# A change to a kernel

A Trainium2 kernel in Tile. Each change is traced through the code before it is run; then its result is given, and at the end why.

## The inputs

From the reference program:

~~~python
D_MODEL = 1024
BATCH = 1
SEQ = 512
DEPTH = 1
CONV_WIDTH = D_MODEL // 2
CONV_KERNEL = 31
N_HEADS = 8
HEAD_DIM = 64
ATT_WIDTH = N_HEADS * HEAD_DIM
N_BRANCH = 2
D_FF = -(-8 * D_MODEL // (3 * 256)) * 256
IN_COLS = 2 * CONV_WIDTH + 3 * ATT_WIDTH + N_BRANCH * D_MODEL
Q_BLOCK = 128
EPS = 1e-6
RET_HEADS = 8
RET_HEAD_DIM = 64
RET_WIDTH = RET_HEADS * RET_HEAD_DIM
RET_CHUNK = 128
MLA_HEADS = 8
MLA_NOPE_DIM = 64
MLA_ROPE_DIM = 32
MLA_V_DIM = 64
MLA_Q_RANK = 256
MLA_KV_RANK = 128
MLA_WIDTH = MLA_HEADS * MLA_V_DIM
MIX_WIDTH = RET_WIDTH + MLA_WIDTH
IN_WIDTH = 4 * RET_WIDTH + MLA_Q_RANK + MLA_KV_RANK + MLA_ROPE_DIM
D_FF_2 = 2816
CONV_WIDTH_2 = 3
ROPE_BASE = 10000.0
_drawn_inputs = setup_inputs
def setup_inputs(seed=0):
    out = dict(first_inputs(seed))
    for name, value in second_inputs(seed + 1).items():
        if name != "x":
            out[name + "_2"] = value
    return out
def setup_inputs(seed=0):
    import zlib
    import numpy as np
    out = dict(_drawn_inputs(seed))
    spreads = {}
    factors = {'pre_mix_g': 3.869,
     'post_mix_g': 3.693,
     'pre_ffn_g': 3.872,
     'post_ffn_g': 5.016,
     'conv_b': 4.258,
     'conv_ln_g': 6.907,
     'conv_ln_b': 7.653,
     'attn_norm_w_2': 3.933,
     'ret_gn_w_2': 8.0,
     'mla_q_norm_w_2': 8.0,
     'mla_kv_norm_w_2': 8.0,
     'ffn_norm_w_2': 13.995,
     'conv_b_2': 27.351,
     'final_norm_w_2': 8.355}
    for name, (base, spread) in spreads.items():
        noise = np.random.default_rng([zlib.crc32(name.encode()), seed]).standard_normal(out[name].shape)
        drawn = base * np.exp(spread * noise) if base else spread * noise
        out[name] = __import__('jax').numpy.asarray(drawn.astype(out[name].dtype))
    for name, factor in factors.items():
        out[name] = (out[name] * factor).astype(out[name].dtype)
    return out
~~~

## The kernel

This version passes the check below. Parts that the changes do not touch are left out, as marked.

~~~python
from contextlib import ExitStack
import numpy as np
import concourse.bass as bass
import concourse.tile as tile
from concourse import mybir
F32 = mybir.dt.float32
F32R = mybir.dt.float32r
BF16 = mybir.dt.bfloat16
I32 = mybir.dt.int32
AF = mybir.ActivationFunctionType
ALU = mybir.AluOpType
AX = mybir.AxisListType
PSUM = bass.MemoryType.PSUM
D = 1024
S = 512
KB = 8
NT = 4
NH = 8
DFF = 2816
NF = DFF // 128
TAPS = 31
EPS = 1e-6
NEG = -1e30
PI = float(np.float32(np.pi))
TWO_PI = 2.0 * np.pi
INV_FREQ = [float.fromhex(t) for t in """
# ... lines 27 to 35 left out
VEC = (
# ... lines 37 to 41 left out
VOFF = {}
NVEC = 0
# ... lines 44 to 46 left out
ROWS = ("post_mix_g", "ga1", "post_ffn_g", "ga2", "final_norm_w_2")
C_ID, C_STRICT, C_CAUSAL, C_KDEC, C_QDEC, C_FREQ = 0, 128, 256, 384, 416, 448
NCONST = 480
ORDER = (
# ... lines 51 to 54 left out
STICK_FILL = (
# ... lines 56 to 58 left out
WIN_OF = {"q": 8, "k": 12}
ORDER += [("win", 8), ("win", 12)]
for _f in STICK_FILL:
    ORDER += [(n, m) if n == "gate" else ("win", WIN_OF[n] + m) for n, m in _f]
for _p in range(4):
    ORDER += [("gate", 2 * _p), ("gate", 2 * _p + 1), ("cout", _p), ("aout", _p)]
# ... lines 65 to 69 left out
for _g in (1, 0, 2):
    ORDER += [("win2", 4 * _g + i) for i in range(4)]
ORDER += [("rg", 0), ("rg", 1), ("uq", 0), ("uq", 1), ("ukv", 0), ("rg", 2), ("rg", 3)]
ORDER += [("wo2", k) for k in range(8)]
for _m in range(NF):
    ORDER += [("up", _m), ("up", NF + _m)]
ORDER += [("down", k) for k in range(NF)]
AOFF = (0, 512, 896, 1152)
AGRP = ((0,), (1,), (2, 3))
NST = 2
def build(tc, nc, a, stop=None):
    stacks = []
    def pool(name, bufs=1, side="left", **kw):
        s = ExitStack()
        p = s.enter_context(tc.tile_pool(name=name, bufs=bufs, side=side, reuse_waits="tile", **kw))
        stacks.append(s)
        return p, s
    def close(*ss):
        for s in ss:
            s.close()
    def finish():
        for s in reversed(stacks):
            s.close()
    def dumpit(name, ap):
        if name in a:
            nc.sync.dma_start(out=a[name], in_=ap)
# ... lines 96 to 101 left out
    def pt():
        ps_t = psT.tile([128, 512], F32, tag="t", name="ps_t")
        return ps_t
    def pp():
        ps_p = psP.tile([128, 512], F32, tag="p", name="ps_p")
        return ps_p
    vec = const.tile([128, NVEC], F32)
    cst = const.tile([128, NCONST], F32)
    identb = const.tile([128, 128], BF16)
    strictb = const.tile([128, 128], BF16)
    causalb = const.tile([128, 128], BF16)
    ones = const.tile([128, 128], F32)
    mhalf = const.tile([128, 8], F32)
    eps1k = const.tile([128, 1], F32)
    zero = const.tile([128, 1], F32)
    halfpi = const.tile([128, 1], F32)
    cact = const.tile([128, 8], F32)
    adab1 = const.tile([128, 48], F32)
    modA = const.tile([128, 2, 8], F32)
    modB = const.tile([128, 2, 8], F32)
    an32 = const.tile([128, 16], F32)
    lat = const.tile([128, 3], F32)
    cos2 = const.tile([128, NT, 64], F32)
    sin2 = const.tile([128, NT, 64], F32)
    cosp = const.tile([128, NT, 32], F32)
    sinp = const.tile([128, NT, 32], F32)
    hh = hpool.tile([128, KB, S], F32R)
    hl = hpool.tile([128, KB, S], F32R)
    ident = cst[:, C_ID:C_ID + 128]
    def vcol(name, i):
        o = VOFF[name] + i
        return vec[:, o:o + 1]
    class W:
        nxt = 0
        got = 0
        ready = {}
        count = 0
        pool_lo = staticmethod(lambda n: True)
    def emit_slab():
        key = ORDER[W.nxt]
        W.nxt += 1
        src = a["w_" + key[0]][key[1]]
        n = src.shape[1]
        w_st = ring.tile([128, 1024], F32, tag="st", bufs=NST, name="w_st")
        w_hi = ring.tile([128, 1024], F32R, tag="hi", bufs=4, name="w_hi")
        w_lo = ring.tile([128, 1024], F32R, tag="lo", bufs=4, name="w_lo")
        nc.sync.dma_start(out=w_st[:, :n], in_=src)
        nc.scalar.copy(w_hi[:, :n], w_st[:, :n])
        W.count += 1
        lo_of(w_lo[:, :n], w_st[:, :n], w_hi[:, :n], nc.gpsimd if W.pool_lo(W.count) else nc.vector)
        W.ready[key] = (w_hi, w_lo)
    def prefetch(n):
        while W.nxt < min(len(ORDER), W.got + n):
            emit_slab()
    def slab(key, ahead=2):
        assert ORDER[W.got] == key, (ORDER[W.got], key)
        W.got += 1
        if W.nxt < W.got:
            emit_slab()
        prefetch(ahead)
        return W.ready.pop(key)
    def mm3(out, lh, ll, rh, rl, start, stop):
        nc.tensor.matmul(out=out, lhsT=lh, rhs=rh, start=start, stop=False)
        nc.tensor.matmul(out=out, lhsT=lh, rhs=rl, start=False, stop=False)
        nc.tensor.matmul(out=out, lhsT=ll, rhs=rh, start=False, stop=stop)
    def lo_of(out, src, hi, eng=None):
        (eng or nc.vector).tensor_tensor(out=out, in0=src, in1=hi.bitcast(F32), op=ALU.subtract)
    def mtile(ps, w, rh, rl, nk, width, c0=0, t0=0, t1=S):
        wh, wl = w
        for k in range(nk):
            c = k * width + c0
            mm3(
                ps[:, t0:t1], wh[:, c:c + 128], wl[:, c:c + 128],
                rh[:, k, t0:t1], rl[:, k, t0:t1], k == 0, k == nk - 1,
            )
    def transposes(ps, srcs):
        for j, s in enumerate(srcs):
            r = s.shape[1]
            nc.tensor.transpose(out=ps[:r, j * 128:(j + 1) * 128], in_=s, identity=ident)
    def rstd(ss0, ss1, n_eps):
        q = sm.tile([128, 1], F32, tag="q", name="q")
        if ss1 is None:
            nc.vector.tensor_tensor(out=q, in0=ss0, in1=n_eps, op=ALU.add)
        else:
            nc.vector.scalar_tensor_tensor(
                out=q, in0=ss0, scalar=ss1, in1=n_eps, op0=ALU.add, op1=ALU.add
            )
        r = sm.tile([128, 1], F32, tag="r", name="r")
        nc.gpsimd.tensor_tensor(out=r, in0=q, in1=mhalf[:, 0:1], op=ALU.pow)
        return r
    def sumsq(src, jp):
        ss = sm.tile([128, 1], F32, tag="ss", name="ss")
        junk = jp.tile([128, 1024], BF16, tag="junk", name="junk", bufs=1)
        n = src.shape[1]
        nc.scalar.activation(out=junk[:, :n], in_=src, func=AF.Square, accum_out=ss)
        return ss
    def norm_of(x_t, jp, xn):
        r = rstd(sumsq(x_t, jp), None, eps1k)
        nc.vector.tensor_scalar(out=xn, in0=x_t, scalar1=r, scalar2=None, op0=ALU.mult)
    def evac_h(ps, kb, t0, n, sc, bi, ep):
        dh = hh[:, kb, t0:t0 + n]
        dl = hl[:, kb, t0:t0 + n]
        if bi is None:
            nc.scalar.activation(out=dh, in_=ps, func=AF.Identity, scale=sc)
            nc.vector.scalar_tensor_tensor(
                out=dl, in0=ps, scalar=sc, in1=dh.bitcast(F32), op0=ALU.mult, op1=ALU.subtract
            )
        else:
            nc.scalar.activation(out=dh, in_=ps, func=AF.Identity, scale=sc, bias=bi)
            hf = ep.tile([128, 512], F32, tag="hf", name="hf", bufs=2)
            nc.vector.tensor_scalar(
                out=hf[:, :n], in0=ps, scalar1=sc, scalar2=bi, op0=ALU.mult, op1=ALU.add
            )
            lo_of(dl, hf[:, :n], dh, nc.gpsimd)
    def to_h(xns, t0, scale, bias, ep):
        n = len(xns) * 128
        for kb in range(KB):
            ps = pt()
            transposes(ps, [xn[:, kb * 128:(kb + 1) * 128] for xn in xns])
            evac_h(ps[:, :n], kb, t0, n, scale(kb), bias(kb) if bias else None, ep)
    def gemm_tok(keys, operand, ncols, resident, seg=1):
        halves = (ncols + 511) // 512
        w = ncols // halves
        banks = {}
        for tt in range(NT):
            for hf in range(halves):
                banks[tt, hf] = (pt if tt == 0 and halves == 2 else pp)()
        nk = len(keys)
        ws = {}
        def run(ks, tts, hfs=range(halves)):
            for kk in ks:
                wh, wl = ws[kk]
                for j in range(seg):
                    rh, rl = operand(kk * seg + j)
                    for tt in tts:
                        hs = slice(tt * 128, tt * 128 + 128)
                        for hf in hfs:
                            c = j * ncols + hf * w
                            mm3(
                                banks[tt, hf][:, :w], rh[:, hs], rl[:, hs], wh[:, c:c + w], wl[:, c:c + w],
                                kk == 0 and j == 0, kk == nk - 1 and j == seg - 1,
                            )
        for kk in range(nk - resident):
            ws[kk] = slab(keys[kk])
            run([kk], range(NT))
        tail = range(nk - resident, nk)
        for kk in tail:
            ws[kk] = slab(keys[kk], 2 if kk < nk - 1 else 0)
        for tt in range(NT):
            for hf in range(halves):
                run(tail, (tt,), (hf,))
            if tt == NT - 1:
                prefetch(2)
            yield tt, banks
    def h_operand(k):
        return hh[:, k, :], hl[:, k, :]
    def update(banks, tt, x_in, x_out, grow, bp):
        if grow is None:
            for hf in range(2):
                cs = slice(512 * hf, 512 * hf + 512)
                nc.vector.tensor_tensor(out=x_out[:, cs], in0=banks[tt, hf], in1=x_in[:, cs], op=ALU.add)
            return
        r = rstd(sumsq(banks[tt, 0], bp), sumsq(banks[tt, 1], bp), eps1k)
        for hf in range(2):
            cs = slice(512 * hf, 512 * hf + 512)
            y = bp.tile([128, 512], F32, tag="y", name="y", bufs=2)
            nc.vector.scalar_tensor_tensor(
                out=y, in0=banks[tt, hf], scalar=r, in1=grow[:, cs], op0=ALU.mult, op1=ALU.mult
            )
            (nc.vector if hf == 0 else nc.gpsimd).tensor_tensor(
                out=x_out[:, cs], in0=x_in[:, cs], in1=y, op=ALU.add
            )
    def boundary(gen, x_in, x_out, grow, scale, bias, bp, after=None):
        xns = []
        for tt, banks in gen:
# ... lines 277 to 280 left out
            xn = bp.tile([128, D], F32, tag="xn", name="xn", bufs=3)
# ... lines 282 to 286 left out
    class ADA:
        pool, tag, bufs = ring, "st", NST
    def ada_acc(chunk, ap_):
        accs = []
        for hf in range(2):
            ad = ADA.pool.tile([128, 4, 256], F32, tag=ADA.tag, bufs=ADA.bufs, name="ad")
            nc.sync.dma_start(out=ad, in_=a["ada"][chunk][:, 4 * hf:4 * hf + 4, :])
            accs.append((ad, ap_.tile([128, 256], F32, tag=f"acc{hf}", name="acc", bufs=1)))
        for b in range(4):
            for hf, (ad, acc) in enumerate(accs):
                sc = cact[:, 4 * hf + b:4 * hf + b + 1]
                if b == 0:
                    nc.vector.tensor_scalar(out=acc, in0=ad[:, b, :], scalar1=sc, scalar2=None, op0=ALU.mult)
                else:
                    nc.vector.scalar_tensor_tensor(
                        out=acc, in0=ad[:, b, :], scalar=sc, in1=acc, op0=ALU.mult, op1=ALU.add
# ... lines 303 to 308 left out
        ps = pt()
# ... lines 310 to 321 left out
    def ga_row(i, grow, ap_, q, gp=None):
        cs = slice(q * 256, (q + 1) * 256)
        gr = (gp or ap_).tile([128, 2, 256], F32, tag="gr", name="gr", bufs=1)
        for j in range(2):
# ... lines 326 to 329 left out
        ps = pt()
# ... lines 331 to 342 left out
    cacc = endp.tile([128, 4, S], F32)
    of = endp.tile([128, 4, S], F32)
    gat = endp.tile([128, 8, S], F32)
# ... lines 346 to 348 left out
    xs = xin.tile([128, NT, D], F32)
    pos = xin.tile([128, NT], I32)
    for tt in range(NT):
        (nc.scalar if tt % 2 else nc.sync).dma_start(out=xs[:, tt, :], in_=a["x"][tt * 128:(tt + 1) * 128, :])
    nc.gpsimd.dma_start(out=cst, in_=a["const"])
    nc.gpsimd.dma_start(out=pos, in_=a["positions"])
    nc.scalar.activation(out=cact, in_=vec[:, 0:8], func=AF.Silu)
    for _n in ("pre_mix_g", "pre_ffn_g"):
        _o = VOFF[_n]
# ... lines 358 to 378 left out
    def rotary():
        posf = xin.tile([128, NT], F32)
        ang = xin.tile([128, NT, 32], F32)
        rn = xin.tile([128, NT, 32], F32)
# ... lines 383 to 403 left out
        nc.vector.tensor_scalar(out=ang, in0=ang, scalar1=PI, scalar2=-PI, op0=ALU.min, op1=ALU.max)
        nc.scalar.activation(out=sin2[:, :, 32:64], in_=ang, func=AF.Sin)
        nc.scalar.activation(out=rn, in_=ang, func=AF.Abs)
        nc.scalar.activation(out=cos2[:, :, 0:32], in_=rn, func=AF.Sin, scale=-1.0, bias=halfpi)
        nc.vector.tensor_copy(cos2[:, :, 32:64], cos2[:, :, 0:32])
        nc.vector.tensor_scalar(
# ... lines 410 to 414 left out
        nc.vector.tensor_copy(sinp[:, :, 16:32], sin2[:, :, 32:64:2])
    glu_ps = [pp() for _ in range(6)]
    ADA.pool, ADA.tag, ADA.bufs = adp, "ad", 6
    for kb in range(KB):
        ada_cols(0, kb, "pre_mix_g", accp)
        ps = pt()
        transposes(ps, [xs[:, tt, kb * 128:(kb + 1) * 128] for tt in range(NT)])
        evac_h(ps, kb, 0, S, modA[:, 0, kb:kb + 1], modB[:, 0, kb:kb + 1], adp)
        wh, wl = slab(("glu", kb))
        for j in range(6):
            mm3(
                glu_ps[j], wh[:, j * 128:(j + 1) * 128], wl[:, j * 128:(j + 1) * 128],
                hh[:, kb, :], hl[:, kb, :], kb == 0, kb == KB - 1,
            )
    ADA.pool, ADA.tag, ADA.bufs = ring, "st", NST
    rotary()
    close(adp_s, xin_s)
    dumpit("d_h", hh.bitcast(F32))
    vpool, v_s = pool("vpool")
    v1 = vpool.tile([128, NT, NH, 128], F32R)
    cpool, c_s = pool("cpool")
    upad = cpool.tile([128, 4, TAPS - 1 + S], F32)
# ... lines 437 to 440 left out
    def glu_evac(m, val, gate):
        sg = etmp.tile([128, S], F32, tag="sg", name="sg")
        nc.scalar.activation(out=sg, in_=gate, func=AF.Sigmoid)
        nc.vector.tensor_tensor(out=upad[:, m, TAPS - 1:], in0=sg, in1=val, op=ALU.mult)
    def conv_all():
        for m0 in (0, 2):
            for j in range(TAPS):
                for m in (m0, m0 + 1):
                    if j == 0:
# ... lines 450 to 452 left out
                        )
                    else:
                        nc.vector.scalar_tensor_tensor(
                            out=cacc[:, m, :], in0=upad[:, m, j:j + S], scalar=vcol("conv_w", 4 * j + m),
                            in1=cacc[:, m, :], op0=ALU.mult, op1=ALU.add,
                        )
                if j % 3 == 2:
                    yield
        for tt in range(NT):
            ps = pt()
            transposes(ps, [cacc[:, m, tt * 128:(tt + 1) * 128] for m in range(4)])
            st = sm.tile([128, 6], F32, tag="bst", name="st")
            mv = sm.tile([128, 2], F32, tag="bmv", name="mv")
            nc.vector.bn_stats(out=st, in_=ps)
            nc.vector.bn_aggr(out=mv, in_=st)
            q = sm.tile([128, 1], F32, tag="q", name="q")
            nc.vector.tensor_scalar(out=q, in0=mv[:, 1:2], scalar1=EPS, scalar2=None, op0=ALU.add)
            r = sm.tile([128, 1], F32, tag="r", name="r")
            nc.gpsimd.tensor_tensor(out=r, in0=q, in1=mhalf[:, 0:1], op=ALU.pow)
            nc.vector.tensor_scalar(
                out=upad[:, tt, TAPS - 1:], in0=ps, scalar1=mv[:, 0:1], scalar2=r, op0=ALU.subtract, op1=ALU.mult
            )
            yield
        for m in range(4):
            ps = pt()
            transposes(ps, [upad[:, tt, TAPS - 1 + m * 128:TAPS - 1 + (m + 1) * 128] for tt in range(NT)])
            s = etmp.tile([128, S], F32, tag="sg", name="s")
            nc.scalar.activation(
                out=s, in_=ps, func=AF.Sigmoid, scale=vcol("conv_ln_g", m), bias=vcol("conv_ln_b", m)
            )
            nc.vector.tensor_scalar(
                out=cacc[:, m, :], in0=ps, scalar1=vcol("conv_ln_g", m), scalar2=vcol("conv_ln_b", m),
                op0=ALU.mult, op1=ALU.add,
            )
            nc.gpsimd.tensor_tensor(out=cacc[:, m, :], in0=cacc[:, m, :], in1=s, op=ALU.mult)
            yield
    for m in range(3):
        glu_evac(m, glu_ps[m], glu_ps[3 + m])
    val = pp()
    mtile(val, slab(("win", 3)), hh, hl, KB, 128)
    gate = pp()
    mtile(gate, slab(("win", 7)), hh, hl, KB, 128)
    glu_evac(3, val, gate)
    conv = conv_all()
    def step(g, n=1):
        for _ in range(n):
            next(g, None)
    def evac_v(ps, vt):
        src = (ps if len(ps.shape) == 3 else ps.rearrange("p (h e) -> p h e", e=64))
        nc.scalar.copy(vt[:, :, 0:64], src)
        lo_of(vt[:, :, 64:128], src, vt[:, :, 0:64])
# ... lines 504 to 507 left out
    def halves_of(b):
        return slice(64 * b, 64 * b + 64), slice(64 - 64 * b, 128 - 64 * b)
    def evac_stat(ps, p):
        t = []
        for b in range(2):
            st = p.tile([128, S], F32R, tag=f"st{b}", name=f"st{b}")
            o, z = halves_of(b)
            nc.scalar.copy(st[o], ps[o])
            lo_of(st[z], ps[o], st[o])
            t.append(st)
        return t
    def evac_mov(ps, p):
        t = []
        ml = p.tile([128, S], F32R, tag="ml", name="ml")
        for b in range(2):
            mt = p.tile([128, S], F32R, tag=f"mv{b}", name=f"mv{b}")
            o, z = halves_of(b)
            nc.scalar.copy(mt[o], ps[o])
            nc.scalar.copy(mt[z], ps[o])
            lo_of(ml[o], ps[o], mt[o])
            t.append(mt)
        return t, ml
    def a_tiles(p):
        ah, al = {}, {}
        for g, n in enumerate((512, 384, 384)):
            ah[g] = p.tile([128, n], F32R, tag=f"ah{g}", name="ah", bufs=2)
            al[g] = p.tile([128, n], F32R, tag=f"al{g}", name="al", bufs=2)
        return ah, al
    def a_slice(at, kb, c0, n):
        g = min(kb, 2)
        c = (256 if kb == 3 else 0) + c0
        return at[g][:, c:c + n]
    def a_transposes(blocks, p):
        ah, al = a_tiles(p)
        for g, grp in enumerate(AGRP):
            ps = pt()
            srcs = [blocks[i][:, kb * 128:(kb + 1) * 128] for kb in grp for i in range(kb, NT)]
            transposes(ps, srcs)
            n = 128 * len(srcs)
            nc.scalar.copy(ah[g][:, :n], ps[:, :n])
            lo_of(al[g][:, :n], ps[:, :n], ah[g][:, :n])
        return ah, al
    def av(vt, h, at, bank=pt):
        ps = bank()
        for kb in range(NT):
            n = S - kb * 128
            for j in range(2):
                nc.tensor.matmul(
                    out=ps[:, kb * 128:S], lhsT=vt(kb, h), rhs=a_slice(at[j], kb, 0, n),
                    start=(kb == 0 and j == 0), stop=(kb == NT - 1 and j == 1),
                )
        return ps
    def combine(ps, h, dst, p):
        o, z = halves_of(h % 2)
        part = p.tile([128, S], F32, tag="part", name="part", bufs=1)
        nc.scalar.copy(part[o], ps[z])
        nc.vector.tensor_tensor(out=dst[o], in0=ps[o], in1=part[o], op=ALU.add)
    def stick_head(h):
        p, b = divmod(h, 2)
        o, _ = halves_of(b)
        qs, ks, kl = qk[p]
        blocks = []
        for i in range(NT):
            n = (i + 1) * 128
            qb = slice(i * 128, n)
            z = pp()
            nc.tensor.matmul(out=z[:, :n], lhsT=qs[b][:, qb], rhs=ks[b][:, :n], start=True, stop=False)
            nc.tensor.matmul(out=z[:, :n], lhsT=qs[b][o, qb], rhs=kl[o, :n], start=False, stop=False)
            nc.tensor.matmul(out=z[:, qb], lhsT=identb, rhs=strictb, start=False, stop=True)
            sp = apool.tile([128, n], F32, tag=f"sp{i}", name="sp")
            kp = apool.tile([128, S], F32, tag="kp", name="kp")
            nc.scalar.activation(out=kp[:, :n], in_=z[:, :n], func=AF.Sigmoid, scale=-0.125)
            nc.scalar.activation(out=sp, in_=z[:, :n], func=AF.Sigmoid, scale=0.125)
            nc.vector.tensor_tensor_scan(
                out=kp[:, :n][:, ::-1], data0=kp[:, :n][:, ::-1], data1=zero.broadcast_to([128, n]),
                initial=1.0, op0=ALU.mult, op1=ALU.add,
            )
            (nc.gpsimd if h < 6 else nc.vector).tensor_tensor(
                out=sp[:, 0:n - 1], in0=sp[:, 0:n - 1], in1=kp[:, 1:n], op=ALU.mult
            )
            blocks.append(sp)
        yield
        at = a_transposes(blocks, apool)
        yield
        combine(av(lambda kb, h: v1[:, kb, h, :], h, at), h, of[:, p, :], apool)
        yield
    def pipeline(heads, order, between):
        n = len(heads)
        for t in range(n + len(order) - 1):
            for s in order:
                if 0 <= t - s < n:
                    next(heads[t - s])
            between(t)
    def gate_tile(m):
        g = pp()
        mtile(g, slab(("gate", m)), hh, hl, KB, 128)
        return g
    qk = {}
    def qk_tile(n, p):
        ps = pp()
        mtile(ps, slab(("win", WIN_OF[n] + p)), hh, hl, KB, 128)
        if n == "q":
            qk[p] = (evac_stat(ps, qkp),)
        else:
            qk[p] += evac_mov(ps, qkp)
    def stick_between(t):
        for n, m in STICK_FILL[t] if t < len(STICK_FILL) else ():
            if n == "gate":
                g = gate_tile(m)
                nc.scalar.activation(out=gat[:, m - 8, :], in_=g, func=AF.Sigmoid)
            else:
                qk_tile(n, m)
            step(conv, 3)
        if t >= 5:
            ada_cols(1, t - 5, "pre_ffn_g", accp)
# ... lines 623 to 627 left out
    close(a_s, qk_s, e_s, c_s, v_s)
    W.pool_lo = lambda n: False
    mpool, m_s = pool("mpool", side="right")
    mh = mpool.tile([128, KB, S], F32R)
    ml_ = mpool.tile([128, KB, S], F32R)
    spl, spl_s = pool("spl")
    u2h = spl.tile([128, 4, S], F32R)
    u2l = spl.tile([128, 4, S], F32R)
    oh = spl.tile([128, 4, S], F32R)
    ol = spl.tile([128, 4, S], F32R)
    mtmp, mt_s = pool("mtmp", 4)
    grow_p, _gs = pool("growp", side="right")
    ADA.pool, ADA.tag, ADA.bufs = mtmp, "ad", 2
    grow1 = grow_p.tile([128, D], F32)
    for p in range(4):
        gs = []
        for j in range(2):
            g = gate_tile(2 * p + j)
            sg = endp.tile([128, S], F32, tag="sg", name="sg", bufs=2) if p == 0 else mtmp.tile(
                [128, S], F32, tag="sg", name="sg"
            )
            nc.scalar.activation(out=sg, in_=g, func=AF.Sigmoid)
            gs.append(sg)
        if p == 0:
            for m in range(4):
                nc.scalar.copy(u2h[:, m, :], cacc[:, m, :])
                lo_of(u2l[:, m, :], cacc[:, m, :], u2h[:, m, :])
                nc.scalar.copy(oh[:, m, :], of[:, m, :])
                lo_of(ol[:, m, :], of[:, m, :], oh[:, m, :])
        cw = slab(("cout", p))
        for j in range(2):
            yc = pp()
            mtile(yc, cw, u2h, u2l, 4, 256, c0=128 * j)
            nc.vector.tensor_tensor(out=gs[j], in0=gs[j], in1=yc, op=ALU.mult)
        aw = slab(("aout", p))
        for j in range(2):
            m = 2 * p + j
            ya = pp()
            mtile(ya, aw, oh, ol, 4, 256, c0=128 * j)
            nc.vector.tensor_tensor(out=gat[:, m, :], in0=gat[:, m, :], in1=ya, op=ALU.mult)
            nc.gpsimd.tensor_tensor(out=gs[j], in0=gs[j], in1=gat[:, m, :], op=ALU.add)
            nc.scalar.copy(mh[:, m, :], gs[j])
            lo_of(ml_[:, m, :], gs[j], mh[:, m, :])
        for kb in ((5, 6), (7,), (), ())[p]:
            ada_cols(1, kb, "pre_ffn_g", accp)
        for q in ((0,), (1, 2), (3,), ())[p]:
            ga_row(0, grow1, accp, q, mtmp)
    dumpit("d_m", mh.bitcast(F32))
    ADA.pool, ADA.tag, ADA.bufs = ring, "st", NST
    close(mt_s, spl_s, endp_s)
    xpool, x_s = pool("xp")
    x1 = xpool.tile([128, NT, D], F32)
    nc.sync.dma_start(out=x1, in_=a["x"].rearrange("(t p) d -> p t d", p=128))
    bp, bp_s = pool("bp1")
    gen = gemm_tok([("wo", k) for k in range(8)], lambda k: (mh[:, k, :], ml_[:, k, :]), D, 4)
    x1t = lambda tt: x1[:, tt, :]
    boundary(
        gen, x1t, x1t, grow1, lambda kb: modA[:, 1, kb:kb + 1], lambda kb: modB[:, 1, kb:kb + 1], bp
    )
    dumpit("d_x1", x1)
    dumpit("d_h2", hh.bitcast(F32))
    close(bp_s, _gs, m_s)
    if stop == "wo":
        return finish()
    def ffn_in(tag, evac, extra=None, split=None):
        first = []
        for m in range(2):
            first.append((pp(), slab((tag, m)), pp(), slab((tag, NF + m), 2 - m)))
        for t0 in (0, 256):
            for g, wg, u, wu in first:
                mtile(g, wg, hh, hl, KB, 128, 0, t0, t0 + 256)
                mtile(u, wu, hh, hl, KB, 128, 0, t0, t0 + 256)
        for m, (g, _, u, _) in enumerate(first):
            evac(m, g, u)
        for m in range(2, NF):
            if extra:
                extra(m)
            if m >= NF - 4:
                split(m - NF + 4)
            g = pp()
            mtile(g, slab((tag, m)), hh, hl, KB, 128)
            u = pp()
            mtile(u, slab((tag, NF + m)), hh, hl, KB, 128)
            evac(m, g, u)
    def g_operand(gf, gp):
        made = {}
        def get(k):
            if k not in made:
                gh = gp.tile([128, S], F32R, tag="gh", name="gh", bufs=6)
                gl = gp.tile([128, S], F32R, tag="gl", name="gl", bufs=6)
                nc.scalar.copy(gh, gf[:, k, :])
                lo_of(gl, gf[:, k, :], gh)
                made[k] = (gh, gl)
            return made[k]
        return get
    gpool, g_s = pool("gpool")
    gf = gpool.tile([128, NF, S], F32)
    grow2 = gpool.tile([128, D], F32)
    g1 = g_operand(gf, gpool)
    ftmp, f_s = pool("ftmp", 2)
    def evac1(m, g, u):
        sg = ftmp.tile([128, S], F32, tag="sg", name="sg")
        nc.scalar.activation(out=sg, in_=g, func=AF.Silu)
        nc.vector.tensor_tensor(out=gf[:, m, :], in0=sg, in1=u, op=ALU.mult)
    ad2, ad2_s = pool("ad2")
    ffn_in("fin", evac1, lambda m: ga_row(1, grow2, ad2, m // 4 - 1) if m in (4, 8, 12, 16) else None, g1)
    close(ad2_s, f_s)
    bp, bp_s = pool("bp2")
    gen = gemm_tok([("fout", k) for k in range(NF)], g1, D, 4)
    x2d = nc.dram_tensor("x2_spill", [S, D], F32, kind="Internal").ap()
    def spill(tt, xo):
        nc.gpsimd.dma_start(out=x2d[tt * 128:(tt + 1) * 128, :], in_=xo)
    boundary(gen, x1t, x1t, grow2, lambda kb: an32[:, kb:kb + 1], None, bp, after=spill)
    dumpit("d_x2", x1)
    close(bp_s, g_s, x_s)
# ... lines 743 to 745 left out
    kpe = lp.tile([128, NT, 1, 32], F32)
    of2 = lp.tile([128, 4, S], F32)
    rgt = lp.tile([128, 4, S], F32)
    vv, vv_s = pool("vv", 3, side="right")
    rp, rp_s = pool("rp", side="right")
    def v_quad():
        v_q = vv.tile([128, NT, 4, 128], F32R, tag="v", name="v_q")
        return v_q
    v3 = [v_quad() for _ in range(2)]
    cTh = rp.tile([128, 3, S], F32R)
    cTl = rp.tile([128, 3, S], F32R)
    rt, rt_s = pool("rt", 2, side="right")
    rqk, rqk_s = pool("rqk", side="right")
    rq = rqk.tile([128, NT, 512], F32)
    rk = rqk.tile([128, NT, 512], F32)
    def rope(dst, src, tc_, ts_, n, half, p, add_eng):
        sw = p.tile([128, n, 2 * half], F32, tag=f"sw{n * half}", name="sw", bufs=2)
        d2 = 2 * half
        nc.vector.tensor_tensor(
            out=sw[:, :, 0:half], in0=src[:, :, half:d2], in1=ts_[:, None, 0:half].broadcast_to([128, n, half]),
            op=ALU.mult,
        )
        nc.vector.tensor_tensor(
            out=sw[:, :, half:d2], in0=src[:, :, 0:half], in1=ts_[:, None, half:d2].broadcast_to([128, n, half]),
            op=ALU.mult,
        )
        nc.vector.tensor_tensor(
            out=dst, in0=src, in1=tc_[:, None, :].broadcast_to([128, n, d2]), op=ALU.mult
        )
        add_eng.tensor_tensor(out=dst, in0=dst, in1=sw, op=ALU.add)
    cp, cp_s = pool("cp")
    cT = cp.tile([128, NT, 384], F32)
    epsq = cp.tile([128, 2], F32)
    nc.vector.memset(epsq[:, 0:1], 256 * EPS)
    nc.vector.memset(epsq[:, 1:2], 128 * EPS)
    for tt, banks in gemm_tok([("c2", i) for i in range(4)], h_operand, 416, 4, seg=2):
        b = banks[tt, 0]
        for j, (c0, c1) in enumerate(((0, 256), (256, 384))):
            r = rstd(sumsq(b[:, c0:c1], cp), None, epsq[:, j:j + 1])
            nc.vector.tensor_scalar(out=cT[:, tt, c0:c1], in0=b[:, c0:c1], scalar1=r, scalar2=None, op0=ALU.mult)
        rope(
            kpe[:, tt], b[:, 384:416].rearrange("p (h e) -> p h e", h=1), cosp[:, tt], sinp[:, tt], 1, 16, cp,
            nc.vector,
        )
    def win2_group(gi):
        return gemm_tok([("win2", 4 * gi + i) for i in range(4)], h_operand, 512, 2, seg=2)
    def tok_rope(gen, dst):
        for tt, banks in gen:
            src = banks[tt, 0].rearrange("p (h e) -> p h e", e=64)
            rope(
                dst[:, tt, :].rearrange("p (h e) -> p h e", e=64), src, cos2[:, tt], sin2[:, tt], NH, 32, cp,
                nc.gpsimd,
            )
    tok_rope(win2_group(1), rk)
    for kb in range(3):
        ps = pt()
        transposes(ps, [cT[:, tt, kb * 128:(kb + 1) * 128] for tt in range(NT)])
        sc = lat[:, kb:kb + 1]
        nc.scalar.activation(out=cTh[:, kb, :], in_=ps, func=AF.Identity, scale=sc)
        nc.vector.scalar_tensor_tensor(
            out=cTl[:, kb, :], in0=ps, scalar=sc, in1=cTh[:, kb, :].bitcast(F32), op0=ALU.mult, op1=ALU.subtract
# ... lines 807 to 809 left out
    def ret_stack(p):
        ps = pt()
        transposes(ps, [rk[:, tt, p * 128:(p + 1) * 128] for tt in range(NT)])
        ks = evac_stat(ps, rt)
        ps = pt()
        transposes(ps, [rq[:, tt, p * 128:(p + 1) * 128] for tt in range(NT)])
        rstk[p] = (ks,) + evac_mov(ps, rt)
    gen = win2_group(2)
    def evac_v3(t):
        tt, banks = t
        for j in range(2):
            evac_v(banks[tt, 0][:, 256 * j:256 * j + 256], v3[j][:, tt])
# ... lines 822 to 828 left out
    def ret_head(h):
        p, b = divmod(h, 2)
        o, _ = halves_of(b)
        ks, qs, ql = rstk[p]
        ah, al = a_tiles(rt)
        for kb in range(NT):
            n = S - kb * 128
            js = slice(kb * 128, (kb + 1) * 128)
            z = pp()
            nc.tensor.matmul(out=z[:, :n], lhsT=ks[b][:, js], rhs=qs[b][:, kb * 128:], start=True, stop=False)
            nc.tensor.matmul(out=z[:, :n], lhsT=ks[b][o, js], rhs=ql[o, kb * 128:], start=False, stop=True)
            sc = cst[:, C_KDEC + kb * 8 + h:C_KDEC + kb * 8 + h + 1]
            dh = a_slice(ah, kb, 0, n)
            dl = a_slice(al, kb, 0, n)
            nc.scalar.activation(out=dh, in_=z[:, :n], func=AF.Identity, scale=sc)
            nc.vector.scalar_tensor_tensor(
                out=dl, in0=z[:, :n], scalar=sc, in1=dh.bitcast(F32), op0=ALU.mult, op1=ALU.subtract
            )
            for d in (dh, dl):
                nc.gpsimd.affine_select(
                    out=d[:, 0:128], in_=d[:, 0:128], pattern=[[1, 128]], compare_op=ALU.is_ge, fill=0.0,
                    base=0, channel_multiplier=-1,
                )
        yield
        combine(av(lambda kb, h: v3[h // 4][:, kb, h % 4, :], h, (ah, al)), h, of2[:, p, :], rt)
        yield
    def group_norm(p):
        ps = pt()
        transposes(ps, [of2[:, p, tt * 128:(tt + 1) * 128] for tt in range(NT)])
        src = ps.rearrange("p (g e) -> p g e", e=64)
        mu = sm.tile([128, 8], F32, tag="mu", name="mu", bufs=2)
        nc.vector.tensor_reduce(out=mu, in_=src, axis=AX.X, op=ALU.add)
        nc.vector.tensor_scalar(out=mu, in0=mu, scalar1=1.0 / 64.0, scalar2=None, op0=ALU.mult)
        xc = gn.tile([128, 8, 64], F32, tag="xc", name="xc")
        nc.vector.tensor_tensor(out=xc, in0=src, in1=mu[:, :, None].broadcast_to([128, 8, 64]), op=ALU.subtract)
        sq = gn.tile([128, 8, 64], F32, tag="sq", name="sq")
        nc.scalar.activation(out=sq, in_=xc, func=AF.Square)
        va = sm.tile([128, 8], F32, tag="va", name="va", bufs=2)
        nc.vector.tensor_reduce(out=va, in_=sq, axis=AX.X, op=ALU.add)
        qd = cst[:, C_QDEC + 8 * p:C_QDEC + 8 * p + 8]
        nc.vector.tensor_tensor(out=va, in0=va, in1=qd, op=ALU.mult)
        nc.vector.tensor_tensor(out=va, in0=va, in1=qd, op=ALU.mult)
        nc.vector.tensor_scalar(out=va, in0=va, scalar1=1.0 / 64.0, scalar2=EPS, op0=ALU.mult, op1=ALU.add)
        rs = sm.tile([128, 8], F32, tag="rs", name="rs", bufs=2)
        nc.gpsimd.tensor_tensor(out=rs, in0=va, in1=mhalf, op=ALU.pow)
        nc.vector.tensor_tensor(out=rs, in0=rs, in1=qd, op=ALU.mult)
        nc.vector.tensor_tensor(out=xc, in0=xc, in1=rs[:, :, None].broadcast_to([128, 8, 64]), op=ALU.mult)
        yield
        ps = pt()
        transposes(ps, [xc[:, 2 * tt:2 * tt + 2, :].rearrange("p g e -> p (g e)") for tt in range(NT)])
        nc.vector.scalar_tensor_tensor(
            out=rgt[:, p, :], in0=ps, scalar=vcol("ret_gn_w_2", p), in1=rgt[:, p, :], op0=ALU.mult, op1=ALU.mult
        )
    def rg_tile(m):
        g = pp()
        mtile(g, slab(("rg", m)), hh, hl, KB, 128)
        nc.scalar.activation(out=rgt[:, m, :], in_=g, func=AF.Silu)
    lat_ = {}
    def open_latent():
        close(rqk_s)
        mla, lat_["mla_s"] = pool("mla")
        lat_["q"] = mla.tile([128, NT, NH, 96], F32, name="qtok")
        lat_["k"] = mla.tile([128, NT, NH, 96], F32, name="ktok")
        lat_["v"] = [v_quad() for _ in range(2)]
        lat_["mtp"], lat_["mtp_s"] = pool("mtp", 2)
    def latent_tile(tt):
        qtok, ktok, v2, mtp = (lat_[n] for n in ("q", "k", "v", "mtp"))
        if tt == 0:
            lat_["uq"] = [slab(("uq", 0), 1), slab(("uq", 1), 1)]
            lat_["uk"] = slab(("ukv", 0), 1)
        uq, uk = lat_["uq"], lat_["uk"]
        hs = slice(tt * 128, (tt + 1) * 128)
        nc.gpsimd.tensor_copy(ktok[:, tt, :, 64:96], kpe[:, tt].broadcast_to([128, NH, 32]))
        for hf in range(2):
            ps = pp()
            cs = slice(384 * hf, 384 * hf + 384)
            for k in range(2):
                mm3(ps[:, :384], cTh[:, k, hs], cTl[:, k, hs], uq[k][0][:, cs], uq[k][1][:, cs], k == 0, k == 1)
            src = ps[:, :384].rearrange("p (h e) -> p h e", e=96)
            dst = qtok[:, tt, 4 * hf:4 * hf + 4, :]
            nc.scalar.copy(dst[:, :, 0:64], src[:, :, 0:64])
            rope(dst[:, :, 64:96], src[:, :, 64:96], cosp[:, tt], sinp[:, tt], 4, 16, mtp, nc.gpsimd)
            ps = pp()
            cs = slice(512 * hf, 512 * hf + 512)
            mm3(ps, cTh[:, 2, hs], cTl[:, 2, hs], uk[0][:, cs], uk[1][:, cs], True, True)
            src = ps.rearrange("p (h e) -> p h e", e=128)
            nc.scalar.copy(ktok[:, tt, 4 * hf:4 * hf + 4, 0:64], src[:, :, 0:64])
            evac_v(src[:, :, 64:128], v2[hf][:, tt])
    gns = [group_norm(p) for p in range(4)]
    NORM_AT = ((4, 6), (6, 8), (9, 11), (11, 13))
    def norm_between(t):
        for g, at in zip(gns, NORM_AT):
            if t in at:
                next(g, None)
    def ret_between(t):
        if t % 2 == 0 and t // 2 + 1 < 4:
            ret_stack(t // 2 + 1)
        if t in (1, 3):
            rg_tile(t // 2)
        if t == 4:
            open_latent()
        if t >= 5:
            latent_tile(t - 5)
        norm_between(t)
    pipeline([ret_head(h) for h in range(NH)], (1, 0), ret_between)
    close(rt_s, rp_s)
    qtok, ktok, v2, mla_s = (lat_[n] for n in ("q", "k", "v", "mla_s"))
    close(lat_["mtp_s"])
    mt, mt_s = pool("mt", 2)
    def mla_head(h):
        tr = []
        for j, src in enumerate((qtok, ktok)):
            ps = pp()
            transposes(ps, [src[:, tt, h, :] for tt in range(NT)])
            th = mt.tile([128, S], F32R, tag=f"th{j}", name="th")
            tl = mt.tile([128, S], F32R, tag=f"tl{j}", name="tl")
            nc.scalar.copy(th[:96], ps[:96])
            lo_of(tl[:96], ps[:96], th[:96])
            tr += [th, tl]
        qh, ql, kh, kl = tr
        yield
        blocks = []
        for i in range(NT):
            n = (i + 1) * 128
            qb = slice(i * 128, n)
            z = pp()
            mm3(z[:, :n], qh[:96, qb], ql[:96, qb], kh[:96, :n], kl[:96, :n], True, False)
            nc.tensor.matmul(out=z[:, qb], lhsT=identb, rhs=causalb, start=False, stop=True)
            nm = sm.tile([128, 1], F32, tag="nm", name="nm")
            nc.vector.tensor_reduce(out=nm, in_=z[:, :n], axis=AX.X, op=ALU.max, negate=True)
            sp = mt.tile([128, n], F32, tag=f"sp{i}", name="sp")
            l = sm.tile([128, 1], F32, tag="l", name="l")
            nc.scalar.activation(out=sp, in_=z[:, :n], func=AF.Exp, bias=nm, accum_out=l)
            rl = sm.tile([128, 1], F32, tag="rl", name="rl")
            nc.vector.reciprocal(out=rl, in_=l)
            nc.gpsimd.tensor_tensor(out=sp, in0=sp, in1=rl.broadcast_to([128, n]), op=ALU.mult)
            blocks.append(sp)
        yield
        at = a_transposes(blocks, mt)
        yield
        p = h // 2
        if h % 2 == 0:
            opair[p] = mt.tile([128, S], F32, tag="op", name="opr", bufs=2)
        combine(av(lambda kb, h: v2[h // 4][:, kb, h % 4, :], h, at, pp), h, opair[p], mt)
        if h % 2 == 1:
            nc.scalar.copy(hh[:, 4 + p, :], opair[p])
            lo_of(hl[:, 4 + p, :], opair[p], hh[:, 4 + p, :])
        yield
    opair = {}
    MLA_ORDER = (3, 1, 0, 2)
    def mla_between(t):
        if t < 2:
            rg_tile(2 + t)
        norm_between(t + 9)
        if t >= 3 and t < 7:
            p = t - 3
            nc.scalar.copy(hh[:, p, :], rgt[:, p, :])
            lo_of(hl[:, p, :], rgt[:, p, :], hh[:, p, :], nc.gpsimd)
    pipeline([mla_head(h) for h in range(NH)], MLA_ORDER, mla_between)
    dumpit("d_ret", hh[:, 0:4, :].bitcast(F32))
    dumpit("d_mla", hh[:, 4:8, :].bitcast(F32))
    close(mt_s, mla_s, gn_s, lp_s, vv_s)
    x3p, x3_s = pool("x3p")
    x3 = x3p.tile([128, NT, D], F32)
    nc.gpsimd.dma_start(out=x3, in_=x2d.rearrange("(t p) d -> p t d", p=128))
    x3t = lambda tt: x3[:, tt, :]
    bp, bp_s = pool("bp3")
    gen = gemm_tok([("wo2", k) for k in range(8)], h_operand, D, 4)
    boundary(gen, x3t, x3t, None, lambda kb: an32[:, 8 + kb:9 + kb], None, bp)
    dumpit("d_x3", x3)
    close(bp_s)
    if stop == "x3":
        return finish()
    gpool, g_s = pool("gpool2")
    gf = gpool.tile([128, NF, S], F32)
    fnw = gpool.tile([128, D], F32)
    nc.gpsimd.dma_start(out=fnw, in_=a["rows"][4:5, :].broadcast_to([128, D]))
    nc.gpsimd.tensor_scalar(out=fnw, in0=fnw, scalar1=32.0, scalar2=0.0, op0=ALU.mult, op1=ALU.add)
    g2 = g_operand(gf, gpool)
    ftmp, f_s = pool("ftmp2", 2)
    def evac2(m, g, u):
        cs = []
        for j, ps in enumerate((g, u)):
            f = NF * j + m
            c = ftmp.tile([128, S], F32, tag=f"c{j}", name="c")
            nc.scalar.activation(
                out=c, in_=ps, func=AF.Identity, scale=vcol("conv_w_2", 2 * 2 * NF + f), bias=vcol("conv_b_2", f)
            )
            for t in (1, 0):
                d = 2 - t
                nc.vector.scalar_tensor_tensor(
                    out=c[:, d:], in0=ps[:, 0:S - d], scalar=vcol("conv_w_2", t * 2 * NF + f), in1=c[:, d:],
                    op0=ALU.mult, op1=ALU.add,
                )
            cs.append(c)
        sg = ftmp.tile([128, S], F32, tag="sg", name="sg")
        nc.scalar.activation(out=sg, in_=cs[0], func=AF.Silu)
        nc.vector.tensor_tensor(out=gf[:, m, :], in0=sg, in1=cs[1], op=ALU.mult)
    ffn_in("up", evac2, None, g2)
# ... lines 1028 to 1030 left out
    for tt, banks in gen:
        x_t = x3[:, tt, :]
        ss = []
        for hf in range(2):
            cs = slice(512 * hf, 512 * hf + 512)
            nc.vector.tensor_tensor(out=x_t[:, cs], in0=banks[tt, hf], in1=x_t[:, cs], op=ALU.add)
            ss.append(sumsq(x_t[:, cs], bp))
        r = rstd(ss[0], ss[1], eps1k)
        ot = bp.tile([128, D], F32, tag="ot", name="ot", bufs=2)
        for hf in range(2):
            cs = slice(512 * hf, 512 * hf + 512)
            nc.vector.scalar_tensor_tensor(
                out=ot[:, cs], in0=x_t[:, cs], scalar=r, in1=fnw[:, cs], op0=ALU.mult, op1=ALU.mult
            )
            (nc.sync if hf else nc.scalar).dma_start(out=a["out"][tt * 128:(tt + 1) * 128, cs], in_=ot[:, cs])
    finish()
def _slab_t(w, tiles):
    k, n = w.shape
    w4 = w.reshape(k // 128, 128, n // 128, 128)
    return np.ascontiguousarray(w4.transpose(2, 1, 0, 3)[tiles]).reshape(len(tiles), 128, k)
def _slab_k(w, seg):
    k, n = w.shape
    return np.ascontiguousarray(w.reshape(k // (128 * seg), seg, 128, n).transpose(0, 2, 1, 3)).reshape(
        k // (128 * seg), 128, seg * n
    )
def _cols(v):
    v = np.asarray(v)
    return np.ascontiguousarray(v.reshape(-1, 128).T)
# ... lines 1059 to 1116 left out
def kernel(**inputs):
# ... lines 1118 to 1122 left out
    for n, v in arrays.items():
        aps[n] = nc.dram_tensor("in_" + n, v.shape, mybir.dt.from_np(v.dtype), kind="ExternalInput").ap()
    aps["out"] = nc.dram_tensor("out_0", (S, D), F32, kind="ExternalOutput").ap()
# ... lines 1126 to 1130 left out
~~~

## The check

Each version is built for the chip and then run in the instruction-level simulator with its race detector on. The run must end, and the outputs must be finite and agree with the reference within bounds. A version can fail by a data race, a semaphore race, a deadlock, NaN or inf, wrong values, a read of memory that it has not written, or a refusal by the build. The simulator fills memory that was never written with NaN and refuses most reads of bytes that still belong to an earlier tile. Tile gives a tile its slot at its first write; tiles of one tag take their slots in the order in which the code first writes them, while other ready work may be reordered; a deadlock over slots is found when the kernel is built.

## Change 1, to the kernel above

~~~diff
--- before.py
+++ after.py
@@ -166,9 +166,9 @@
         nc.tensor.matmul(out=out, lhsT=ll, rhs=rh, start=False, stop=stop)
     def lo_of(out, src, hi, eng=None):
         (eng or nc.vector).tensor_tensor(out=out, in0=src, in1=hi.bitcast(F32), op=ALU.subtract)
-    def mtile(ps, w, rh, rl, nk, width, c0=0, t0=0, t1=S):
+    def mtile(ps, w, rh, rl, nk, width, c0=0, t0=0, t1=S, ks=None):
         wh, wl = w
-        for k in range(nk):
+        for k in ks or range(nk):
             c = k * width + c0
             mm3(
                 ps[:, t0:t1], wh[:, c:c + 128], wl[:, c:c + 128],
@@ -879,10 +879,16 @@
         nc.vector.scalar_tensor_tensor(
             out=rgt[:, p, :], in0=ps, scalar=vcol("ret_gn_w_2", p), in1=rgt[:, p, :], op0=ALU.mult, op1=ALU.mult
         )
-    def rg_tile(m):
-        g = pp()
-        mtile(g, slab(("rg", m)), hh, hl, KB, 128)
-        nc.scalar.activation(out=rgt[:, m, :], in_=g, func=AF.Silu)
+    def rg_tiles():
+        for m in range(4):
+            g = pp()
+            w = slab(("rg", m))
+            for k0 in range(0, KB, 2):
+                mtile(g, w, hh, hl, KB, 128, ks=range(k0, k0 + 2))
+                if k0 == KB - 2:
+                    nc.scalar.activation(out=rgt[:, m, :], in_=g, func=AF.Silu)
+                yield
+    rg = rg_tiles()
     lat_ = {}
     def open_latent():
         close(rqk_s)
@@ -923,8 +929,8 @@
     def ret_between(t):
         if t % 2 == 0 and t // 2 + 1 < 4:
             ret_stack(t // 2 + 1)
-        if t in (1, 3):
-            rg_tile(t // 2)
+        if t < 4:
+            step(rg, 2)
         if t == 4:
             open_latent()
         if t >= 5:
@@ -967,23 +973,18 @@
         at = a_transposes(blocks, mt)
         yield
         p = h // 2
-        if h % 2 == 0:
-            opair[p] = mt.tile([128, S], F32, tag="op", name="opr", bufs=2)
-        combine(av(lambda kb, h: v2[h // 4][:, kb, h % 4, :], h, at, pp), h, opair[p], mt)
-        if h % 2 == 1:
-            nc.scalar.copy(hh[:, 4 + p, :], opair[p])
-            lo_of(hl[:, 4 + p, :], opair[p], hh[:, 4 + p, :])
+        combine(av(lambda kb, h: v2[h // 4][:, kb, h % 4, :], h, at, pp), h, of2[:, p, :], mt)
         yield
-    opair = {}
-    MLA_ORDER = (3, 1, 0, 2)
+    MLA_ORDER = (0, 1, 3, 2)
     def mla_between(t):
-        if t < 2:
-            rg_tile(2 + t)
+        if t < 8:
+            step(rg)
         norm_between(t + 9)
-        if t >= 3 and t < 7:
-            p = t - 3
-            nc.scalar.copy(hh[:, p, :], rgt[:, p, :])
-            lo_of(hl[:, p, :], rgt[:, p, :], hh[:, p, :], nc.gpsimd)
+        if t >= 8:
+            for p in ((0, 1), (2, 3), (4, 5, 6, 7))[t - 8]:
+                src = rgt[:, p, :] if p < 4 else of2[:, p - 4, :]
+                nc.scalar.copy(hh[:, p, :], src)
+                lo_of(hl[:, p, :], src, hh[:, p, :], nc.gpsimd if p % 2 else nc.vector)
     pipeline([mla_head(h) for h in range(NH)], MLA_ORDER, mla_between)
     dumpit("d_ret", hh[:, 0:4, :].bitcast(F32))
     dumpit("d_mla", hh[:, 4:8, :].bitcast(F32))
~~~

### Trace

1. Hunks, in order.
 - `mtile` gains `ks`, a subset of the k loop. It leaves the PSUM accumulation flags, `k == 0` and `k == nk - 1`, as they were.
 - `rg_tile(m)` becomes the generator `rg_tiles`. It gives four yields per m, two k each, holds one `pp()` bank and one slab over the yields, and writes `rgt[:, m, :]` on its fourth part.
 - `ret_between` takes two parts per tick for t < 4.
 - `mla_head` drops `opair` (tag "op") and combines into `of2[:, p, :]`. Its writes to `hh`/`hl` 4..7 are gone.
 - `MLA_ORDER` becomes (0, 1, 3, 2).
 - `mla_between` takes one part per tick for t < 8 and does every `hh`/`hl` write at t = 8, 9, 10.

2. Flags in the split `mtile`. `for k in ks or range(nk)` receives range(0,2), (2,4), (4,6), (6,8), all non-empty. Start is `k == 0`, so only the first part opens the group, and `k == nk - 1` falls in the last. The Trainium skill's PSUM page says a start clears the bits of the whole bank on the quadrants written. Another tile's start would hurt only if it shared the bank, and `g` has a full [128, 512] F32 bank, 2048 bytes, of its own. Other groups running between the parts do not disturb the sum.

3. Does the held bank starve the others? `glu_ps` holds six `pp()` tiles at once, so the tag has at least six slots. One is now held for three MLA ticks. Each tick first-writes about seven others (two transposes, four `z`, one `av`), each consumed by evacuations inside its own stage. Slots come from a free pool, so five remaining ones serve these. No cycle appears.

4. Slab order and ring. ORDER holds rg0, rg1, uq0, uq1, ukv0, rg2, rg3, wo2.
 - Retention t = 0,1 covers rg0 and t = 2,3 covers rg1. At t = 5 `latent_tile(0)` takes uq0, uq1 and ukv0.
 - MLA t = 0 takes rg2 and t = 4 takes rg3. The assertion holds each time.
 - With four slots, ukv0 reuses rg0's, whose last read was at t = 1. rg2 reuses rg1's, last read at t = 3.
 - At MLA t = 0, rg3 and wo2 0 reuse uq0 and uq1, last read at retention t = 8. At t = 4, wo2 1 reuses ukv0's.
 Every release is already traced when its slot is wanted.

5. New stage order. In MLA tick t the calls are stage 0 of head t, stage 1 of t-1, stage 3 of t-3, stage 2 of t-2. The `mt` pool has two buffers.
 - `th`/`tl`: head t is written while head t-1 is still to be read, so two are live.
 - `sp{i}`: head t-1 is written while t-2 awaits stage 2, again two.
 - `ah`/`al`: t-3 is read before t-2 writes.
 The tags fit.

6. Is `of2` free for MLA results? Retention's last stage of head 7 writes `of2[:, 3]` at retention t = 8. `group_norm(2)` reads `of2[:, 2]` in its first half at index 9, MLA t = 0. `group_norm(3)` reads `of2[:, 3]` at index 11, MLA t = 2. MLA head h writes `of2[:, h//2]` at t = h + 3: t = 3,4 for p = 0, up to t = 9,10 for p = 3. All norm reads come earlier in the trace, so the reuse orders as write-after-read.

7. `hh`/`hl` overwriting. Tile 3 of rg reads all eight `hh` blocks through t = 7. The copies start at t = 8. Blocks 4..7 are copied at t = 10, after head 7's stage 3 in the same tick. GpSimd's `lo_of` operands are SBUF on odd p. These writes hold.

8. Who writes `rgt[:, p, :]` before the norm reads it? The second half of `group_norm(p)` has `in0=ps, ..., in1=rgt[:, p, :]` and writes the same slice. `NORM_AT` is `((4, 6), (6, 8), (9, 11), (11, 13))`, unchanged.
 - p = 0: second half at retention t = 6. The fourth part of tile 0 comes at t = 1.
 - p = 1: second half at t = 8, the activation at t = 3.
 - p = 2: second half at index 11, which is MLA t = 2 through `norm_between(t + 9)`.

9. Count the parts for m = 2. Retention used 2 × 4 = 8 yields, exactly tiles 0 and 1. MLA t = 0 resumes into m = 2 with k0 = 0, t = 1 runs k0 = 2, t = 2 runs k0 = 4, and t = 3 runs k0 = 6 with `nc.scalar.activation(out=rgt[:, m, :], ...)`. At t = 2, `step(rg)` leaves the activation unissued, and `norm_between(11)` then traces the multiply that reads `rgt[:, 2, :]`. The old code ran `rg_tile(2)` whole at t = 0.

10. Could the dependency tracker repair the order? Dependencies follow the order in which the accesses are traced. The read comes first, so the later activation is made to wait for it. No printed line fills `rgt` otherwise: `rgt = lp.tile([128, 4, S], F32)` is followed only by the rg activations and the norm's own write. Lines 743-745, 807-809 and 822-828 are left out and are not guessed at.

11. The same for p = 3: its second half is at index 13, MLA t = 4, when tile 3 has just begun with k0 = 0. Its activation comes at t = 7. That slice too is read unwritten. Afterwards both activations would overwrite the product with a bare Silu, so the numbers would be wrong even had the bytes been defined.

12. Weighing. Banks, slab order, pool rotation and the `of2` reuse hold. The certain fault is the VectorE `scalar_tensor_tensor` of `group_norm(2)` at MLA t = 2, which reads `rgt[:, 2, :]` before any instruction has written it. It is met before the wrong Silu overwrite has any effect. NaN is the related symptom, but the unwritten read is the first event. The forecast is a refused read of unwritten or stale bytes.

Verdict before the run: it reads memory that it has not written, or goes out of bounds (chance of passing: 3 in 100).

### Result

The version read memory that it had not written, or went out of bounds.

~~~text
RuntimeError: Attempt to read data for sbuf tensor rgt_6155 (id: 902) accessed memory that's potentially conflicting with
  - x1_3109 (line 679, 
~~~

## Trying a fix

Steps 9 and 11 found it: VectorE reads `rgt[:, 2, :]` at index 11 and would read slice 3 at 13, before their Silu. The cut message's `rgt_6155` is the tensor read, likely on stale bytes of `x1_3109`. Later norms keep the spread.

~~~diff
--- before.py
+++ after.py
@@ -922,5 +922,5 @@
             evac_v(src[:, :, 64:128], v2[hf][:, tt])
     gns = [group_norm(p) for p in range(4)]
-    NORM_AT = ((4, 6), (6, 8), (9, 11), (11, 13))
+    NORM_AT = ((4, 6), (6, 8), (9, 12), (12, 16))
     def norm_between(t):
         for g, at in zip(gns, NORM_AT):
~~~

Index 12 is MLA t = 3 and index 16 is t = 7; `step(rg)` precedes `norm_between` there, so both Silu writes come first. At 12 `zip` finishes norm 2 before norm 3 starts, so `xc` still needs one live tile. Norm 3 reads `of2[:, 3]` at t = 3, before head 6 writes it at t = 9, and `rgt` is copied from t = 8. The main risk is a slot deadlock from the held PSUM bank, which appears small. Chance of passing: 88 in 100.

The patched version passed the check.

The run confirms that the later norm ticks, three entries of `NORM_AT`, end the refused read and build without a slot deadlock; the patched version was not run on a chip. It cures the fault and keeps the change's spread of rg parts. What it gives up is the norms' earlier place in the tick order: norm 2 finishes one MLA tick later, norm 3 three ticks later. Taking two parts per tick for MLA t < 4 would, by the code's order, mend it in `mla_between` instead; that was not run.

## Why change 1 failed

The deciding rule comes from the check: memory must be written before it is read, and the tracker keeps the order in which conflicting accesses are traced. Before the change, whole `rg_tile(2)` and `rg_tile(3)` calls at MLA t = 0 and 1 protected these reads.

By the code's order the output on a chip would be wrong too, though this was not run: stale bytes are multiplied, then the late Silus overwrite the gated product before the copies at t = 9.

The trace in hindsight. Steps 8 and 9 decided it, by setting the norm's index against the four-part count. The result shows that some bytes of `rgt` were still unwritten when they were read; it does not print which slice. Step 11's second instance is also real in the code, and the patched version does not have it, since tile 3's Silu and its read now fall in the same tick, t = 7, the Silu first. Steps 3 and 4 are supported by the build, which finds a deadlock over slots and let this version through to the simulator's refused read. Step 10 set the left-out lines aside without leaning on them.

To carry over. When a whole producer call is split into parts spread over pipeline ticks, compute the tick of its last part, where the write sits, and compare it with the tick of every consumer scheduled by a separate table such as `NORM_AT`, including call order inside one tick.
